# A change to a kernel

A Trainium2 kernel in Tile. Each change is traced through the code before it is run; then its result is given, and at the end why.

## The inputs

From the reference program:

~~~python
D_MODEL = 1024
BATCH = 1
SEQ = 256
DEPTH = 2
GRID_W = 64
MEM_LEN = 256
HEAD_DIM = 64
Q_BLOCK = 128
ROPE_THETA = 10000.0
LN_EPS = 1e-5
RMS_EPS = 1e-6
NA_HEADS = 4
NA_ROWS = 8
NA_COLS = 16
GQA_HEADS = 8
GQA_KV_HEADS = 2
GQA_GROUP = GQA_HEADS // GQA_KV_HEADS
MLA_HEADS = 4
MLA_Q_RANK = 256
MLA_KV_RANK = 128
MLA_NOPE = 64
MLA_ROPE = 32
MLA_V = 64
N_BRANCH = 3
A_WIDTH = NA_HEADS * HEAD_DIM
B_WIDTH = GQA_HEADS * HEAD_DIM
C_WIDTH = MLA_HEADS * MLA_V
IN_SPLITS = (A_WIDTH, A_WIDTH, A_WIDTH,
             B_WIDTH, GQA_KV_HEADS * HEAD_DIM, GQA_KV_HEADS * HEAD_DIM,
             MLA_Q_RANK, MLA_KV_RANK, MLA_ROPE,
             N_BRANCH * D_MODEL)
IN_COLS = sum(IN_SPLITS)
MEM_HEADS = 4
MEM_HEAD_DIM = D_MODEL // MEM_HEADS
D_FF = ((8 * D_MODEL // 3 + 127) // 128) * 128
N_EXPERTS = 8
TOP_K = 2
N_DENSE = (DEPTH + 1) // 2
N_MOE = DEPTH // 2
ALPHA = (2 * DEPTH) ** 0.25
BETA = (8 * DEPTH) ** -0.25
ATT_HEADS = D_MODEL // HEAD_DIM
MAX_REACH = 2048
def setup_inputs(seed=0):
    out = dict(first_inputs(seed))
    for name, value in second_inputs(seed + 1).items():
        if name != "x":
            out[name + "_2"] = value
    return out
def setup_inputs(seed=0):
    import zlib
    import numpy as np
    out = dict(_drawn_inputs(seed))
    spreads = {}
    factors = {'na_rpb': 2.83,
     'gqa_q_norm': 8.0,
     'gqa_k_norm': 8.0,
     'mla_q_norm': 4.377,
     'mla_kv_norm': 3.814,
     'ssm_a_re_2': 200.0,
     'ssm_glu_b_2': 8.0,
     'ssm_a_im_2': 30.76,
     'ssm_log_dt_2': 34.648,
     'ssm_b_re_2': 42.792,
     'ssm_b_im_2': 42.856,
     'ssm_c_re_2': 43.44,
     'ssm_c_im_2': 42.568}
    for name, (base, spread) in spreads.items():
        noise = np.random.default_rng([zlib.crc32(name.encode()), seed]).standard_normal(out[name].shape)
        drawn = base * np.exp(spread * noise) if base else spread * noise
        out[name] = jnp.asarray(drawn.astype(out[name].dtype))
    for name, factor in factors.items():
        out[name] = (out[name] * factor).astype(out[name].dtype)
    return out
~~~

## The kernel

This version passes the check below. Parts that the changes do not touch are left out, as marked.

~~~python
import math
from contextlib import ExitStack, contextmanager, nullcontext
import numpy as np
import concourse.bass as bass
import concourse.tile as tile
from concourse import mybir
from concourse.bass import ds, ts
F32 = mybir.dt.float32
F32R = mybir.dt.float32r
I32 = mybir.dt.int32
BF16 = mybir.dt.bfloat16
AF = mybir.ActivationFunctionType
# ... lines 13 to 15 left out
P = 128
T = 256
D = 1024
DEPTH = 2
ALPHA = (2 * DEPTH) ** 0.25
LN_EPS = 1e-5
RMS_EPS = 1e-6
D_FF = 2816
NE = 8
NEG = -1e30
RAW, WHL, LNF = 6, 4, 2
QB = "naqk"
MSHARE, ESHARE = 0, 3
# ... lines 29 to 41 stand in the diff
XR, RR = 4, 2
ER, EX, EL, EY = 3, 1, 5, 24
EARLY = ([(0, i) for i in range(4, 9)] + [(ER, i) for i in range(5)] + [(EL, 0), (EL, 1)],
# ... lines 45 to 50 stand in the diff
    return nc.vector
HT = 128
C_LNG, C_LNB = 0, 56
C_MQ, C_MKV = 112, 116
C_PRE = 118
C_PSC = 134
C_D, C_GB = 150, 154
C_N = 158
class Cat:
    def __init__(self, *xs):
        self.at = [(x, k) for x in xs for k in range(x[0].shape[1])]
    def __getitem__(self, i):
        return _CatPart(self, i)
class _CatPart:
    def __init__(self, cat, i):
        self.cat, self.i = cat, i
    def __getitem__(self, key):
        x, k = self.cat.at[key[1]]
        return x[self.i][(key[0], k) + tuple(key[2:])]
class Net:
    def __init__(self, ctx, tc, I):
        self.tc, self.nc, self.I = tc, tc.nc, I
        nc = self.nc
        E = ctx.enter_context
# ... lines 75 to 80 left out
        self.sm = E(tc.tile_pool(name="sm", bufs=2))
# ... lines 82 to 84 left out
        self.turn = self.share = self.spare = 0
        self.after = None
        self.step = None
        self.ring, self.ringat = None, -1
        self.cst = {}
        for n in ("ident", "pp"):
# ... lines 91 to 94 left out
        self.pp = self.cst["pp"]
    @contextmanager
    def phase(self, name):
        with self.tc.tile_pool(name=name, bufs=1, reuse_waits="tile") as p:
# ... lines 99 to 101 left out
    def mmps(self, name="ps", tag="ps"):
        return self.pm.tile([P, 512], F32, tag=tag, name=name, bufs={"ps": 3, "sc": 2, "pv": 1}[tag])
    def tps(self, name="tp"):
        return self.pt.tile([P, 512], F32, tag="tp", name=name)
    def bcast(self, row, n, tag, bufs=1):
        t = self.keep.tile([P, n], F32, tag=tag, name=tag, bufs=bufs)
        self.rowload(t, row)
        return t
    def rsqrt(self, out, var, n, eps, scale=1.0):
        v = self.nc.vector
        ve = self.sm.tile([P, n], F32, tag="rs_v", name="rs_v", bufs=3)
        t = self.sm.tile([P, n], F32, tag="rs_t", name="rs_t", bufs=3)
        v.tensor_scalar(ve, var, scale, eps, op0=ALU.mult, op1=ALU.add)
# ... lines 115 to 136 left out
    def wtile(self, src, name="w"):
# ... lines 138 to 145 left out
        after = None
        if self.spare or self.share and self.turn % self.share == 0:
            sub, after = nc.gpsimd, self.after if self.spare else None
            self.spare = max(0, self.spare - 1)
        queue = self.tc.issue_after(after.ins) if after else nullcontext()
        H = self.wh.tile([P, kb, n], F32R, tag="wh", name=f"{name}_h")
        L = self.wl.tile([P, kb, n], F32R, tag="wl", name=f"{name}_l")
        if isinstance(raw, list):
            parts = [(raw[a], a, a + 1) for a in range(kb)]
        else:
            step = max(1, 1024 // n)
            parts = [(raw[:, a:min(kb, a + step)], a, min(kb, a + step)) for a in range(0, kb, step)]
        for r, a, b in parts:
            nc.scalar.copy(H[:, a:b], r)
            with queue:
                sub.tensor_tensor(L[:, a:b], r, H[:, a:b].bitcast(F32), op=ALU.subtract)
        return H, L
    def split(self, src, H, L, scale=None):
        nc = self.nc
        if scale is None:
            ins = nc.scalar.copy(H, src)
            nc.vector.tensor_tensor(L, src, H.bitcast(F32), op=ALU.subtract)
        else:
            ins = nc.scalar.activation(H, src, AF.Copy, scale=scale)
            nc.vector.scalar_tensor_tensor(L, src, scale, H.bitcast(F32), op0=ALU.mult, op1=ALU.subtract)
        return ins
    def mm3(self, ps, sH, sL, mH, mL, first, last, skip=False):
        mm = self.nc.tensor.matmul
        mm(ps, sH, mH, start=first, stop=False, skip_group_check=skip)
        mm(ps, sL, mH, start=False, stop=False, skip_group_check=skip)
        mm(ps, sH, mL, start=False, stop=last, skip_group_check=skip)
    def xT(self, kb, tag, bufs=1):
# ... lines 178 to 180 left out
        H = pool.tile([P, kb, T], F32R, tag=tag + "h", name=tag + "h", bufs=bufs)
        L = pool.tile([P, kb, T], F32R, tag=tag + "l", name=tag + "l", bufs=bufs)
        return H, L
    def lin_tok(self, x, w, c0, n, evac, name="w", tag="ps", lag=False):
        xH, xL = x[0], x[1]
        kb = w.shape[0] // P
        steps = list(range(0, kb, 2))
        ps = [self.mmps(tag=tag) for _ in range(2)]
        tail = steps[-WHL:] if lag else []
        late = []
        def go(h, a, H, L):
            for k in range(a, min(kb, a + 2)):
                self.mm3(ps[h][:, :n], xH[:, k, ts(h, P)], xL[:, k, ts(h, P)], H[:, k - a], L[:, k - a],
                         k == 0, k == kb - 1)
        for a in steps:
            H, L = self.wtile(w[a * P:min(kb, a + 2) * P, c0:c0 + n], name)
            go(0, a, H, L)
            if a in tail:
                late.append((1, a, H, L))
            else:
                go(1, a, H, L)
        if lag:
            evac(0, ps[0][:, :n])
        for q in late:
            go(*q)
        for h in range(1 if lag else 0, 2):
            evac(h, ps[h][:, :n])
    def lin_tok_pair(self, x, w, evac):
        for c in range(2):
            self.lin_tok(x, w, 512 * c, 512, evac(c), name="wpo", tag=("ps", "sc")[c], lag=(c == 1))
    def lin_feat(self, x, w, c0, n, evac, name="w", tag="ps"):
        for c in range(0, n, 2 * P):
            ps = self.mmps(tag=tag)
            self.feat_mm(x, w, c0 + c, [ps[:, ts(i, T)] for i in range(2)], name, bank=True)
            for i in range(2):
                evac(c // P + i, ps[:, ts(i, T)])
    def feat_mm(self, x, w, c0, outs, name="w", bank=False):
        n = len(outs) - 1
        kb = w.shape[0] // P
        for a in range(0, kb, 4):
            b = min(kb, a + 4)
            H, L = self.wtile(w[a * P:b * P, c0:c0 + P * len(outs)], name)
# ... lines 223 to 226 left out
    def transpose_to(self, src, x, k0, half, nblk, gcol=None, bcol=None, scale=None):
        nc = self.nc
        xH, xL = x
        for a in range(0, nblk, 4):
# ... lines 231 to 237 left out
            if gcol is None:
                self.split(src3, hh, ll, scale)
            elif bcol is None:
                for k in range(a, b):
                    self.evacuated = self.split(src3[:, k - a], hh[:, k - a], ll[:, k - a], gcol[:, k:k + 1])
            else:
                f = self.sm.tile([P, 4, P], F32, tag="lnf", name="lnf", bufs=LNF)
                for k in range(a, b):
                    g, o = gcol[:, k:k + 1], bcol[:, k:k + 1]
                    if k - a < 3:
                        self.evacuated = nc.scalar.activation(f[:, k - a], src3[:, k - a], AF.Identity, scale=g,
# ... lines 249 to 252 left out
                nc.vector.tensor_tensor(ll, f[:, :b - a], hh.bitcast(F32), op=ALU.subtract)
# ... lines 254 to 256 left out
    def ln_stats(self, r, st=None):
        v = self.nc.vector
        mv = self.sm.tile([P, 2], F32, tag="ln_mv", name="ln_mv")
        rs = self.sm.tile([P, 1], F32, tag="ln_rs", name="ln_rs")
        nb = self.sm.tile([P, 1], F32, tag="ln_nb", name="ln_nb")
        if st is None:
            st = self.sm.tile([P, 2, 6], F32, tag="ln_st", name="ln_st")
# ... lines 264 to 268 left out
    def ln_scale(self, r, rs, nb):
        self.nc.scalar.activation(r[:, :512], r[:, :512], AF.Identity, scale=rs, bias=nb)
        self.nc.vector.tensor_scalar(r[:, 512:], r[:, 512:], rs, nb, op0=ALU.mult, op1=ALU.add)
    def layer_norm(self, r, idx, half, x):
        _, rs, nb = self.ln_stats(r)
        self.ln_scale(r, rs, nb)
        self.transpose_to(r, x, 0, half, 8, self.pp[:, C_LNG + 8 * idx:], self.pp[:, C_LNB + 8 * idx:])
# ... lines 276 to 284 left out
    def rowload(self, t, row):
        src = bass.AP(tensor=row.tensor, offset=row.offset, ap=[[0, P], [1, t.shape[-1]]])
        self.nc.sync.dma_start(t, src)
    def rtile(self):
        return self.keep.tile([P, D], F32, tag="rt", name="rt", bufs=2)
    def new_h(self):
        return [self.keep.tile([P, D], F32, tag=f"h{t}", name=f"h{t}", bufs=1) for t in range(2)]
# ... lines 292 to 301 left out
    def residual_sum(self, x, w, mid=None):
# ... lines 303 to 308 left out
        for c in range(2):
            self.lin_tok(x, w, c * 512, 512, evac(c), name="wres", lag=(c == 1))
# ... lines 311 to 321 left out
        ps = self.mmps("sc", "sc")
# ... lines 323 to 327 left out
    def att_probs(self, ps, scale, bias=None, pr=None):
# ... lines 329 to 331 left out
        mx = self.sm.tile([P, 2], F32, tag="mx", name="mx", bufs=4)
        ng = self.sm.tile([P, 2], F32, tag="ng", name="ng", bufs=4)
        sm = self.sm.tile([P, 2], F32, tag="sm", name="sm", bufs=4)
        src = ps.rearrange("p (i k) -> p i k", k=T)
        if bias is not None:
            for i in range(2):
                v.tensor_tensor_reduce(pr[:, i], src[:, i], bias[:, i], scale, -3e38, op0=ALU.add, op1=ALU.max,
                                       accum_out=mx[:, i:i + 1])
            src, scale = pr, 1.0
        else:
            v.tensor_reduce(mx, src, axis=AX.X, op=ALU.max)
        v.tensor_scalar(ng, mx, -scale, None, op0=ALU.mult)
        for i in range(2):
            nc.scalar.activation(pr[:, i], src[:, i], AF.Exp, scale=scale, bias=ng[:, i:i + 1],
                                 accum_out=sm[:, i:i + 1])
        v.reciprocal(sm, sm)
        for i in range(2):
            NRM(nc).tensor_scalar(pr[:, i], pr[:, i], sm[:, i:i + 1], None, op0=ALU.mult)
        return pr
    def att_pT(self, pr, causal=False):
# ... lines 352 to 357 left out
        if causal:
            nc.scalar.copy(pT[:, 0], tp[:, :T])
            nc.scalar.copy(pT[:, 1, P:], tp[:, T + P:])
        else:
            nc.scalar.copy(pT, tp.rearrange("p (k q) -> p k q", q=T))
        return pT
    def att_pv(self, vs, pTs, causal=False):
        ps = self.mmps("pv", "pv")
# ... lines 366 to 374 left out
    def rope(self, dst, src, cos, sin, half, tmp):
# ... lines 376 to 380 left out
        t1, t2 = tmp[:, 0], tmp[:, 1]
        v.tensor_tensor(t1, a, s, op=ALU.mult)
        v.tensor_tensor(t2, b, s, op=ALU.mult)
        v.tensor_tensor(dst[:, :, :half], a, c, op=ALU.mult)
        v.tensor_tensor(dst[:, :, half:], b, c, op=ALU.mult)
        v.tensor_tensor(dst[:, :, :half], dst[:, :, :half], t2, op=ALU.subtract)
# ... lines 387 to 392 left out
    def hybrid(self, x, l):
        nc, v, act = self.nc, self.nc.vector, self.act
        I = self.I
# ... lines 396 to 401 left out
        gn = self.sm.tile([P, 2, 64], F32, tag="gqan", name="gqan", bufs=1)
        for i, n in enumerate(("gqa_q_norm", "gqa_k_norm")):
            row = I[n][l]
            nc.sync.dma_start(gn[:, i], bass.AP(tensor=row.tensor, offset=row.offset, ap=[[0, P], [1, 64]]))
        z = [act.tile([P, 1440], F32, tag=f"z{t}", name=f"z{t}") for t in range(2)]
        def ev(c0, n):
            def f(t, ps):
                if n > 256:
                    nc.scalar.copy(z[t][:, c0:c0 + n // 2], ps[:, :n // 2])
                    nc.vector.tensor_copy(z[t][:, c0 + n // 2:c0 + n], ps[:, n // 2:])
                else:
                    nc.scalar.copy(z[t][:, c0:c0 + n], ps)
            return f
        self.lin_tok(x, w, 1536, 416, ev(1024, 416), name="wc")
        cx = self.xT(3, "cx")
        for t in range(2):
            cz = z[t][:, 1024:1408]
            ss = self.sm.tile([P, 2], F32, tag="css", name="css")
            rr = self.sm.tile([P, 2], F32, tag="crr", name="crr")
            sq = act.tile([P, 256], F32, tag="scrA", name="csq")
            nc.scalar.activation(sq, cz[:, :256], AF.Square, scale=1.0 / 16, accum_out=ss[:, 0:1])
            nc.scalar.activation(sq[:, :128], cz[:, 256:], AF.Square, scale=128 ** -0.5, accum_out=ss[:, 1:2])
# ... lines 424 to 426 left out
            self.transpose_to(cz, cx, 0, t, 2, gcol=self.pp[:, C_MQ + 2 * l:])
            self.transpose_to(cz[:, 256:], cx, 2, t, 1, gcol=self.pp[:, C_MKV + l:])
        qkT = act.tile([P, 4, T], F32, tag="naqk", name="naqk")
        self.lin_feat(x, w, 0, 512, lambda b, ps: nc.scalar.mul(qkT[:, b], ps, 0.125 if b < 2 else 1.0), name="wna")
# ... lines 431 to 433 left out
        def ev_q(t, ps):
            nc.scalar.copy(qc[t], ps.rearrange("p (h d) -> p h d", d=96))
        def ev_kv(t, ps):
            p4 = ps.rearrange("p (h c d) -> p h c d", c=2, d=64)
            nc.scalar.copy(kc[t][:, :, :64], p4[:, :, 0])
            nc.vector.tensor_copy(vc[t], p4[:, :, 1])
        self.lin_tok((cx[0][:, :2], cx[1][:, :2]), I["mla_w_uq"][l], 0, 384, ev_q, name="wuq")
        self.lin_tok((cx[0][:, 2:], cx[1][:, 2:]), I["mla_w_ukv"][l], 0, 512, ev_kv, name="wukv")
        qcT = act.tile([96, 4, T], F32, tag="qcT", name="qcT")
        kcT = act.tile([96, 4, T], F32, tag="kcT", name="kcT")
        for t in range(2):
# ... lines 445 to 449 left out
            for src, dst in ((qc[t], qcT), (kc[t], kcT)):
# ... lines 451 to 453 left out
                nc.scalar.copy(dst[:, :, ts(t, P)], tp[:96].rearrange("p (b q) -> p b q", q=P))
        self.lin_tok(x, w, 512, 512, ev(0, 512), name="wb")
        self.lin_tok(x, w, 1024, 512, ev(512, 512), name="wb")
        yT = self.xT(8, "x")
        def attend(pairs, y0, scale, bias=None):
            def finish(b, hs, pTs):
                o = self.att_pv([vv for _, _, vv in hs], pTs)
                self.split(o, yT[0][:, y0 + b], yT[1][:, y0 + b])
            for b, hs in enumerate(pairs):
                pTs = []
                for i, (q, k, _) in enumerate(hs):
                    pr = None
                    if bias is not None:
                        pr = act.tile([P, 2, T], F32, tag="pr", name="nab", bufs=4)
                        nc.sync.dma_start(pr, bias[2 * b + i].rearrange("(t q) k -> q t k", q=P))
                    pTs.append(self.att_pT(self.att_probs(self.att_scores([q], [k]), scale, pr, pr)))
                finish(b, hs, pTs)
# ... lines 471 to 476 left out
        attend(na, 0, 1.0, I["nab"][l])
        qb = act.tile([P, 4, T], F32, tag=QB, name="qb")
        kb = act.tile([P, T], F32, tag="kb", name="kb")
        for t in range(2):
            qk = z[t][:, 256:896].rearrange("p (h d) -> p h d", d=64)
            sq = act.tile([P, 10, 64], F32, tag="scrA", name="gsq")
            ss = self.sm.tile([P, 10], F32, tag="gss", name="gss")
            rr = self.sm.tile([P, 10], F32, tag="grr", name="grr")
            nc.scalar.activation(sq, qk, AF.Square)
# ... lines 486 to 496 left out
            nc.scalar.copy(qb[:, :, ts(t, P)], tp.rearrange("p (b q) -> p b q", q=P))
            tp = self.tps()
            nc.tensor.transpose(tp[:, :P], qr[:, 8:10, :].rearrange("p h d -> p (h d)"), self.ident)
            nc.scalar.copy(kb[:, ts(t, P)], tp[:, :P])
# ... lines 501 to 503 left out
        attend([[gq(2 * b), gq(2 * b + 1)] for b in range(4)], 2, 0.125)
        ml = [[(qcT[:, 2 * b + i], kcT[:, 2 * b + i], [vc[t][:, 2 * b + i] for t in range(2)]) for i in range(2)]
              for b in range(2)]
        attend(ml, 6, 96 ** -0.5)
        gt, mg, mx = {}, [], []
        def gates(br, c):
            for t in range(2):
                gt[br, c, t] = act.tile([P, 512], F32, tag=f"gt{t}", name=f"gt{t}", bufs=3)
            self.lin_tok(x, w, 1952 + 1024 * br + 512 * c, 512,
                         lambda t, ps: nc.scalar.activation(gt[br, c, t], ps, AF.Tanh, scale=0.5), name="wg")
        def project(br, nm, k0, kn, c):
# ... lines 515 to 521 left out
            self.lin_tok((yT[0][:, k0:k0 + kn], yT[1][:, k0:k0 + kn]), I[nm][l], 512 * c, 512, ev_p, name="wp")
# ... lines 523 to 530 left out
        for br in BRO:
# ... lines 532 to 534 left out
            for c in range(2):
                project(br, nm, k0, kn, c)
                if br == BRO[2]:
                    for t in range(2):
                        self.transpose_to(mg[t][:, ts(c, 512)], mx, 4 * c, t, 4, scale=0.5)
                more(1)
        return mx
    def mem_x(self, tag):
        x = self.xT(8, tag)
        m = self.act.tile([P, 2, D], F32, tag="mraw", name="mraw")
        self.nc.sync.dma_start(m, self.I["mem"].rearrange("(t p) c -> p t c", p=P))
        for t in range(2):
            self.transpose_to(m[:, t], x, 0, t, 8)
        return x
    def memory_k(self, l, memx, part):
        if part == 0:
            self.kmT = self.kvp.tile([P, 8, T], F32, tag="kmT", name="kmT")
        k = self.kmT
        self.lin_feat(memx, self.I["mem_wkv"][l], 256 * part, 256,
                      lambda b, ps: self.nc.scalar.copy(k[:, 2 * part + b], ps), name="wmk")
    def memory_v(self, l, memx, c):
        if c == 0:
            self.vm = self.kvp.tile([P, 2, D], F32, tag="vm", name="vm")
        vm = self.vm
        self.lin_tok(memx, self.I["mem_wkv"][l], D + 512 * c, 512,
                     lambda t, ps: self.nc.scalar.copy(vm[:, t, ts(c, 512)], ps), name="wmv")
    def memory_attention(self, x, l, memx):
        nc, act = self.nc, self.act
        I = self.I
        self.spare = SP[0]
        self.memory_v(l, memx, 0)
        self.spare = 0
        qT = act.tile([P, 8, T], F32, tag="qmT", name="qmT")
        self.lin_feat(x, I["mem_wq"][l], 0, D, lambda b, ps: nc.scalar.copy(qT[:, b], ps), name="wmq")
        yT = self.xT(8, "x")
        pTs = [self.att_pT(self.att_probs(self.att_scores([qT[:, 2 * h + j] for j in range(2)],
                                                          [self.kmT[:, 2 * h + j] for j in range(2)]), 1.0 / 16))
               for h in range(4)]
        self.memory_v(l, memx, 1)
        for h in range(4):
            ps = self.mmps("pv", "pv")
            for j in range(2):
                for kb in range(2):
                    nc.tensor.matmul(ps[:, ts(j, T)], self.vm[:, kb, h * 256 + j * P:h * 256 + j * P + P],
                                     pTs[h][:, kb], start=(kb == 0), stop=(kb == 1))
            self.split(ps.rearrange("p (j q) -> p j q", q=T), yT[0][:, 2 * h:2 * h + 2], yT[1][:, 2 * h:2 * h + 2])
        return yT
    def ffn(self, x, l):
        nc, act = self.nc, self.act
        w = self.I["ffn_w_gu"][0]
        hid = self.xT(22, "hid")
        for c in range(11):
            pss = [self.mmps("gu"), self.mmps("gu", "sc")]
            for i in range(2):
                self.feat_mm(x, w, D_FF * i + 256 * c, [ps[:, ts(i, T)] for ps in pss], "wgu")
            for j, ps in enumerate(pss):
                s = self.sm.tile([P, T], F32, tag="sil", name="sil", bufs=2)
                nc.scalar.activation(s, ps[:, :T], AF.Silu)
                nc.vector.tensor_tensor(s, s, ps[:, T:], op=ALU.mult)
                self.split(s, hid[0][:, 2 * c + j], hid[1][:, 2 * c + j])
        return self.residual(hid, self.I["ffn_w_down"][0], 3 + 3 * l)
    def moe_setup(self, idx):
# ... lines 597 to 607 left out
        for i, c in enumerate((C_LNG, C_LNB)):
            col = self.pp[:, c + 8 * idx:c + 8 * idx + 8].unsqueeze(2).to_broadcast([P, 8, NE])
            v.tensor_tensor(self.rgb[:, :, i], rr, col, op=ALU.mult)
        ps = self.mmps("rsum", "pv")
# ... lines 612 to 616 left out
    def prefetch(self, part):
        nc, act = self.nc, self.act
        if part == 0:
# ... lines 620 to 626 left out
            room += [[self.sm.tile([P, 512], F32, tag="lnf", name="early", bufs=LNF) for _ in range(2)]]
# ... lines 628 to 631 left out
        for (e, i), t in zip(EARLY[part], room):
            c0, a = at[i]
            src = self.I["moe_w_gu"][0, e][a * P:(a + 2) * P, c0:c0 + 512]
            if isinstance(t, list):
# ... lines 636 to 642 left out
    def logits(self, r, c):
# ... lines 644 to 648 left out
        for t in range(2):
# ... lines 650 to 655 left out
            nc.scalar.copy(f[:, a:a + 4], tp.rearrange("p (k q) -> p k q", q=P))
# ... lines 657 to 660 left out
    def route(self, r):
# ... lines 662 to 669 left out
        for t in range(2):
            rs, nb = self.stats[t]
            c = self.sm.tile([P, NE], F32, tag="rlc", name="rlc")
# ... lines 673 to 687 left out
        ps = self.mmps("pos", "pv")
# ... lines 689 to 700 left out
    def gates(self):
# ... lines 702 to 707 left out
        v.tensor_tensor(self.gate, lg, mx.unsqueeze(2).to_broadcast(sh), op=ALU.subtract)
# ... lines 709 to 713 left out
    def experts(self, acc, base, pairs):
# ... lines 715 to 721 left out
        for e0 in pairs:
# ... lines 723 to 728 left out
            for f in range(8):
# ... lines 730 to 736 left out
                for i in range(2):
                    self.split(ps[:, ts(i, P)], xg[i][0][:, f], xg[i][1][:, f])
            for i in range(2):
                self.expert(e0 + i, xg[i], pt[:, :, i], acc)
    def expert(self, e, xg, pt, acc):
# ... lines 742 to 751 left out
        nc.scalar.copy(ps_, tp[:, :256].rearrange("p (t s) -> p t s", s=P))
        gs = self.sm.tile([P, 1], F32, tag="gslot", name="gslot", bufs=2)
        v.tensor_copy(gs, tp[:, 256:257])
        hid = [act.tile([P, 22, P], F32R, tag=f"eh{q}", name=f"eh{q}") for q in "hl"]
        for c in range(6):
            n = min(512, D_FF - 512 * c)
            pa, pg = self.mmps("ea"), self.mmps("eg", "sc")
            for ps, c0 in ((pa, 512 * c), (pg, D_FF + 512 * c)):
                for a in range(0, 8, 2):
                    H, L = self.wtile(wgu[a * P:(a + 2) * P, c0:c0 + n], "we")
# ... lines 762 to 767 left out
            if self.step and e in SSMAT and c in SSMC:
                self.step(ins)
# ... lines 770 to 773 left out
            self.split(tp[:, :n].rearrange("p (k t) -> p k t", t=P), hid[0][:, 4 * c:4 * c + nb],
                       hid[1][:, 4 * c:4 * c + nb])
        py = [self.mmps("ey"), self.mmps("ey", "sc")]
        for c in range(2):
            for a in range(0, 22, 2):
                H, L = self.wtile(wd[a * P:(a + 2) * P, ts(c, 512)], "wd")
# ... lines 780 to 783 left out
            self.split(py[c], yh, yl, gs)
# ... lines 785 to 789 left out
    def moe(self, x, w, idx, between, after):
# ... lines 791 to 802 left out
        hs = [self.keep.tile([P, 2, D], F32R, tag="x" + q, name="hs" + q, bufs=2) for q in "hl"]
# ... lines 804 to 807 left out
        for t in range(2):
            for c in range(2):
                sl = ts(c, 512)
                h = self.h[t][:, sl]
                with self.tc.issue_after(self.anchor.ins):
# ... lines 813 to 815 left out
                    self.split(h, self.hs[0][t][:, sl], self.hs[1][t][:, sl])
        with self.tc.issue_after(self.anchor.ins):
            self.gates()
        for t in range(2):
            nc.scalar.activation(self.h[t], self.h[t], AF.Copy, scale=ALPHA)
# ... lines 821 to 827 left out
        self.spare, self.after = SPARE, ins
        steps = between()
        self.step = lambda ins: self.behind(ins, steps)
# ... lines 831 to 833 left out
        self.share, self.step, self.after, self.ring = 0, None, None, None
# ... lines 835 to 838 left out
        for w, c0, a in after[:RAW]:
            src = w[a * P:(a + 2) * P, c0:c0 + 512]
            ahead[src.tensor.name, src.offset] = self.fetch(src, "we")
        n = nc.values_load(self.cmax[0:1, 0:1], min_val=0, max_val=T)
        with self.tc.If(n > P):
            main = self.rawpool, self.rawat
            self.rawpool, self.rawat = self.keep, dict(tag="rt", bufs=2)
# ... lines 846 to 853 left out
    def moe_norm(self, idx, l):
        nc, v, act = self.nc, self.nc.vector, self.act
        g, b = (act.tile([P, D], F32, tag=f"xg{q}", name=f"xg{q}", bufs=3) for q in "hl")
# ... lines 857 to 859 left out
        for i, c in enumerate((C_LNG, C_LNB)):
            v.tensor_tensor(gp[:, i], self.pp[:, c + 8 * idx:c + 8 * idx + 8],
                            self.pp[:, C_PRE + 8 * l:C_PRE + 8 * l + 8], op=ALU.mult)
# ... lines 863 to 871 left out
    def rms_scale(self, tmp, after):
# ... lines 873 to 875 left out
        ss = self.sm.tile([P, 2], F32, tag="pn_s", name="pn_s")
        rs = act.tile([P, 2], F32, name="pn_r")
        for t in range(2):
            with self.tc.issue_after(after.ins):
                nc.scalar.activation(self.rtile(), self.h[t], AF.Square, accum_out=ss[:, t:t + 1])
        self.rsqrt(rs, ss, 2, RMS_EPS, 1.0 / D)
        ps = self.tps("row")
# ... lines 883 to 886 left out
        row = act.tile([P, T], F32, name="rrow")
        nc.scalar.copy(row, ps[:, :T])
        return rs, row
    def post_norm(self, x, w, l, out=None):
# ... lines 891 to 893 left out
        ss = [self.sm.tile([P, 2], F32, tag="po_s", name="po_s") for t in range(2)]
        def ev(c):
            def f(t, ps):
                j = self.sm.tile([P, 512], F32, tag="lnf", name="sqj", bufs=LNF)
                nc.scalar.activation(j, ps, AF.Square, accum_out=ss[t][:, c:c + 1])
# ... lines 899 to 902 left out
                rs = self.sm.tile([P, 1], F32, tag="po_r", name="po_r")
                self.rsqrt(rs, ss[t][:, 0:1], 1, RMS_EPS, 1.0 / D)
# ... lines 905 to 912 left out
    def pre_norm(self, l):
        x = self.xT(8, "x")
        for t in range(2):
            self.transpose_to(self.h[t], x, 0, t, 8, self.pp[:, C_PRE + 8 * l:])
# ... lines 917 to 922 left out
    def exp_parts(self, x, n, name):
# ... lines 924 to 929 left out
        v.tensor_scalar(k, xx, math.log2(math.e), m, op0=ALU.mult, op1=ALU.add)
# ... lines 931 to 933 left out
        self.horner(q, f, [1.0 / math.factorial(i) for i in range(8, 0, -1)])
# ... lines 935 to 940 left out
    def ssm_prepare(self):
        nc, v, act = self.nc, self.nc.vector, self.act
        I = self.I
# ... lines 944 to 947 left out
        def tt(o, a, b, op):
            v.tensor_tensor(o, a, b, op=op)
            return o
# ... lines 951 to 956 left out
        tt(xr, ar, dt, ALU.mult)
        tt(th, ai, dt, ALU.mult)
# ... lines 959 to 963 left out
        tt(em, q, s, ALU.mult)
        v.tensor_scalar(s, s, -1.0, None, op0=ALU.add)
        tt(em, em, s, ALU.add)
# ... lines 967 to 970 left out
        c3 = 2 * math.pi - c1 - c2
        k, tr = small("ss_k"), small("ss_tr")
        v.tensor_scalar(k, th, 1 / (2 * math.pi), m, op0=ALU.mult, op1=ALU.add)
# ... lines 974 to 978 left out
        v.tensor_scalar(ph, tr, 1 / (2 * math.pi), 3072.0, op0=ALU.mult, op1=ALU.add)
# ... lines 980 to 983 left out
        v.tensor_scalar(pl, pl, 1 / (2 * math.pi), None, op0=ALU.mult)
# ... lines 985 to 987 left out
        tt(h2, hf, hf, ALU.mult)
        F = math.factorial
# ... lines 990 to 997 left out
        tt(re, re, ct, ALU.add)
        tt(im, im, self.decay, ALU.mult)
        yield
        nr, kr, ki = small("ss_nr"), small("ss_kr"), small("ss_ki")
        tt(nr, ar, ar, ALU.mult)
        tt(t1, ai, ai, ALU.mult)
        tt(nr, nr, t1, ALU.add)
        v.reciprocal(nr, nr)
        tt(kr, re, ar, ALU.mult)
        tt(t1, im, ai, ALU.mult)
        tt(kr, kr, t1, ALU.add)
        tt(kr, kr, nr, ALU.mult)
        tt(ki, im, ar, ALU.mult)
        tt(t1, re, ai, ALU.mult)
        tt(ki, ki, t1, ALU.subtract)
        tt(ki, ki, nr, ALU.mult)
        self.cmat = rot.tile([P, 2, 16, 32], F32, tag="ssck", name="ssck")
        for p0 in range(0, 16, 8):
            yield
            q8 = slice(p0, p0 + 8)
            B = [P, 8, 32]
# ... lines 1019 to 1023 left out
            c0, c1 = self.cmat[:, 0, q8], self.cmat[:, 1, q8]
            tt(c0, cm[0], krb, ALU.mult)
            tt(t5, cm[1], kib, ALU.mult)
            tt(c0, c0, t5, ALU.subtract)
            tt(t5, cm[0], kib, ALU.mult)
            tt(c1, cm[1], krb, ALU.mult)
            v.scalar_tensor_tensor(c1, c1, -1.0, t5, op0=ALU.mult, op1=ALU.subtract)
        W = HT + 1
        iot = act.tile([P, W], F32, tag="ssio", name="ssio")
        nc.sync.dma_start(iot, I["iota256"][:, :W])
        self.rot = rot.tile([P, 2, 16, W], F32, tag="rot", name="rot")
        for q4 in range(0, 16, 2):
            yield
            B = [P, 2, W]
            it = iot.unsqueeze(1).to_broadcast(B)
# ... lines 1039 to 1055 stand in the diff
    def ssm(self, u):
        nc, v, act = self.nc, self.nc.vector, self.act
        mm, g = nc.tensor.matmul, SSE(nc)
        NH = T // HT
        B = [P, 2 * NH, HT]
        zs = []
        for po in range(4):
            del zs[:]
            for pq in range(4):
                p = 4 * po + pq
                rows = slice(32 * pq, 32 * pq + 32)
                ps = self.mmps("bu", "sc")
                for j in range(2):
                    mm(ps[:, ts(j, T)], self.bmat[rows, po, j], u[rows, po], start=True, stop=True,
# ... lines 1070 to 1079 left out
                g.tensor_tensor(m1[:, 1], m1[:, 1], m2[:, 0], op=ALU.subtract)
                r = self.decay[:, p:p + 1].to_broadcast([P, HT])
                init = [0.0, 0.0]
                for h in range(NH):
                    if h:
                        ini = self.sm.tile([P, 2], F32, tag="sini", name="sini")
# ... lines 1086 to 1092 left out
                    for j in range(2):
                        v.tensor_tensor_scan(z[:, j, ts(h, HT)], r, m1[:, j, ts(h, HT)], init[j],
                                             op0=ALU.mult, op1=ALU.add)
                v.tensor_tensor(q1, qz, c, op=ALU.mult)
                g.tensor_tensor(q2, qz, s, op=ALU.mult)
                g.tensor_tensor(m1[:, 0], m1[:, 0], m2[:, 1], op=ALU.subtract)
                g.tensor_tensor(m1[:, 1], m1[:, 1], m2[:, 0], op=ALU.add)
                zs.append(m1)
                if pq < 3:
                    yield
            ps = self.mmps("sy", "pv")
            for j in range(2):
# ... lines 1105 to 1112 stand in the diff
        (self.nc.gpsimd if PSIL else self.nc.vector).tensor_tensor(dst, ps, row, op=ALU.mult)
        self.nc.scalar.activation(s, dst, AF.Tanh, scale=0.5)
        self.nc.vector.scalar_tensor_tensor(dst, s, 1.0, dst, op0=ALU.add, op1=ALU.mult)
    def causal_probs(self, pr, q, k, scale, bias):
        nc, v = self.nc, self.nc.vector
        ps = self.mmps("sc", "sc")
        nc.tensor.matmul(ps[:, :P], q[:, :P], k[:, :P], start=True, stop=True)
        nc.tensor.matmul(ps[:, P:3 * P], q[:, P:], k, start=True, stop=True)
        mx, ng, sm = (self.sm.tile([P, 2], F32, tag=n, name=n, bufs=4) for n in ("mx", "ng", "sm"))
        cols = [slice(0, P), slice(P, 3 * P)]
        parts = [pr[:, c] for c in cols]
        for i, c in enumerate(cols):
            v.tensor_tensor_reduce(pr[:, c], ps[:, c], bias[:, c], scale, -3e38, op0=ALU.add, op1=ALU.max,
                                   accum_out=mx[:, i:i + 1])
        v.tensor_scalar(ng, mx, -1.0, None, op0=ALU.mult)
        for i, a in enumerate(parts):
            nc.scalar.activation(a, a, AF.Exp, bias=ng[:, i:i + 1], accum_out=sm[:, i:i + 1])
        v.reciprocal(sm, sm)
        for i, a in enumerate(parts):
            nc.scalar.activation(a, a, AF.Copy, scale=sm[:, i:i + 1])
        return pr
    def causal_pT(self, pr):
# ... lines 1135 to 1138 left out
        self.nc.scalar.copy(pT, tp[:, :3 * P])
        return pT
    def causal_pv(self, vs, pTs):
        ps = self.mmps("pv", "pv")
# ... lines 1143 to 1147 left out
        return ps[:, :T]
    def even(self, x):
        nc, v, act = self.nc, self.nc.vector, self.act
        I = self.I
        w = I["even_w_in_2"][0]
        self.epool = act
        rs, row = self.rms_scale(("pT", 4), self.evacuated)
        re = self.load_tok("rope_e", pool=act)
        bias = act.tile([P, 3 * P], F32, name="dil_bias")
        nc.sync.dma_start(bias, I["dil_bias"])
        y = act.tile([P, 4, T], F32, tag="su", name="su")
        qkT = [act.tile([P, 8, T], F32, tag=n, name=n) for n in ("eqT", "ekT")]
# ... lines 1160 to 1166 stand in the diff
            z = [self.rtile(), self.rtile()]
            for c in range(2):
                self.lin_tok(x, w, D * i + 512 * c, 512, scaled(lambda t: z[t][:, ts(c, 512)]), name="weq")
                between[c]()
            for t in range(2):
                h3 = z[t].rearrange("p (h d) -> p h d", d=64)
                tmp = act.tile([P, 2, 16, 8], F32, tag="etmp", name="etmp")
                self.rope(h3[:, :, :16], h3[:, :, :16], re[:, t, :8], re[:, t, 8:], 8, tmp)
                for a in range(0, 8, 4):
                    tp = self.tps()
                    for b in range(4):
                        nc.tensor.transpose(tp[:, ts(b, P)], z[t][:, ts(a + b, P)], self.ident)
                    nc.scalar.copy(qkT[i][:, a:a + 4, ts(t, P)], tp.rearrange("p (b q) -> p b q", q=P))
        def gate(b, ps):
            ga[b] = act.tile([P, T], F32, tag="ega", name="ega", bufs=2)
            self.silu2(ga[b], ps, row)
        def attend(b):
            pr = self.rtile()
            pTs = [self.causal_pT(self.causal_probs(pr[:, 512 * i:512 * i + 3 * P],
                                                    *(a[64 * i:64 * i + 64, b] for a in qkT), 0.125, bias))
                   for i in range(2)]
            if b % 2 == 0:
                self.lin_feat(x, w, 3072 + P * b, 256, lambda i, ps: gate(b + i, ps), name="wega")
            o = self.causal_pv([[vv[:, t, 64 * (2 * b + i):64 * (2 * b + i) + 64] for t in range(2)]
                                for i in range(2)], pTs)
            m = self.sm.tile([P, T], F32, tag="sil", name="sil", bufs=2)
            (nc.gpsimd if PGA else v).tensor_tensor(m, o, ga[b], op=ALU.mult)
            self.split(m, mx[0][:, b], mx[1][:, b], 0.5)
        self.share, self.spare = ESHARE, 4
        with self.phase("ssm"):
            self.bmat = self.act.tile([P, 4, 2, P], F32, tag="ssb", name="ssb")
            nc.sync.dma_start(self.bmat, I["ssm_b"])
            pairs = self.ssm(y)
            def step(n):
                for _ in range(n):
                    next(pairs, None)
            def state():
                self.lin_feat(x, w, 4096, 512, lambda b, ps: v.tensor_tensor(y[:, b], ps, row, op=ALU.mult), name="weu")
            qk(0, [state, lambda: step(ESTEP[0])])
            qk(1, [lambda: step(ESTEP[0])] * 2)
# ... lines 1207 to 1229 stand in the diff
                s = self.sm.tile([P, T], F32, tag="sil", name="sil", bufs=2)
                nc.scalar.activation(s, ps, AF.Tanh, scale=0.5, bias=hb[:, b:b + 1])
                v.scalar_tensor_tensor(s, s, 1.0, y[:, b], op0=ALU.add, op1=ALU.mult)
                v.tensor_tensor(s, s, gs[:, b], op=ALU.mult)
                self.split(s, smx[0][:, b], smx[1][:, b], 0.125)
            for b in range(ESTEP[4], 8):
                attend(b)
            self.lin_feat(gx, I["ssm_glu_w_2"][0], 0, 512, glu, name="wglu")
            self.share = 0
            self.post_norm(Cat(mx, smx), I["even_w_out_2"][0], 0)
    def odd(self, x, out):
        nc, v, act = self.nc, self.nc.vector, self.act
        I = self.I
# ... lines 1243 to 1245 left out
        self.spare, self.share = SP[3], OSHARE
        rs, row = self.rms_scale(("pn", 5), self.evacuated)
# ... lines 1248 to 1250 left out
        def pool(b, ps):
# ... lines 1252 to 1255 left out
            v.tensor_tensor(u[:, Z:], ps, row, op=ALU.mult)
# ... lines 1257 to 1262 left out
            m = self.sm.tile([P, T], F32, tag="sil", name="pmx", bufs=2)
            v.scalar_tensor_tensor(m, cur[:, Z:], 1.0 / win, u[:, Z:], op0=ALU.mult, op1=ALU.subtract)
            v.tensor_tensor(m[:, :win], cur[:, Z:Z + win], inv[:, g, :win], op=ALU.mult)
            v.tensor_tensor(m[:, :win], m[:, :win], u[:, Z:Z + win], op=ALU.subtract)
            self.split(m, mixed[0][:, b], mixed[1][:, b])
        self.lin_feat(x, w, 0, 2048, pool, name="wou")
        gs = act.tile([P, 16, T], F32, tag="ogs", name="ogs")
        self.lin_feat(x, w, 2048, 2048, lambda b, ps: self.silu2(gs[:, b], ps, row), name="wog")
        yx = self.xT(16, "oy")
        for g in range(4):
            def ev(b, ps, g=g):
                b = 4 * g + b
                s = self.sm.tile([P, T], F32, tag="sil", name="sil", bufs=2)
                v.scalar_tensor_tensor(s, ps, self.pp[:, C_PSC + b:C_PSC + b + 1], gs[:, b],
                                       op0=ALU.mult, op1=ALU.mult)
                self.split(s, yx[0][:, b], yx[1][:, b], 0.5)
            self.lin_feat((mixed[0][:, 4 * g:4 * g + 4], mixed[1][:, 4 * g:4 * g + 4]), I["pool_w_2"][0, g], 0, 512,
                          ev, name="wpl")
        self.post_norm(yx, I["odd_w_out_2"][0], 1, out)
    def run(self, out):
        I = self.I
        with self.phase("kv") as self.kvp:
            with self.phase("start"):
                memx = self.mem_x("x")
                x = self.embed()
                for i in range(4):
                    self.memory_k(0, memx, i)
            for l in range(DEPTH):
                with self.phase(f"hyb{l}"):
                    x = self.hybrid(x, l)
                with self.phase(f"mem{l}"):
                    memx = self.mem_x("mem")
                    self.spare = SPW
                    x = self.residual(x, I["w_out"][l], 1 + 3 * l)
                    self.spare = 0
                    with self.phase("matt"):
                        x = self.memory_attention(x, l, memx)
                    if l == 0:
                        x = self.residual(x, I["mem_wo"][l], 2)
                        self.spare = SP[1]
                        for i in range(2):
                            self.memory_k(1, memx, i)
                        self.spare = 0
                        with self.phase("ffn"):
                            x = self.ffn(x, l)
                        self.spare = SP[2]
                        for i in range(2, 4):
                            self.memory_k(1, memx, i)
                        self.spare = 0
        with self.phase("rot") as self.rotp:
            with self.phase("moe"):
                w = I["even_w_in_2"][0]
                self.moe(x, I["mem_wo"][1], 5, self.ssm_prepare, [(w, c, a) for c in (0, 512) for a in range(0, 8, 2)])
                x = self.moe_norm(6, 0)
            with self.phase("even"):
                self.even(x)
        with self.phase("odd"):
            self.odd(self.pre_norm(1), out)
def tile_kernel(tc, I, out):
    with ExitStack() as ctx:
        Net(ctx, tc, I).run(out)
def layout(inputs):
    f = np.float32
    a = {n: np.ascontiguousarray(v) for n, v in inputs.items()}
    I = {n: a[n] for n in (
        "w_in", "gqa_q_norm", "gqa_k_norm", "mla_w_uq", "mla_w_ukv", "w_proj_a", "w_proj_b", "w_proj_c", "w_out",
        "mem_wq", "mem_wkv", "mem_wo", "ffn_w_gu", "ffn_w_down", "moe_router", "moe_w_gu", "moe_w_down",
# ... lines 1330 to 1336 left out
    lng = np.concatenate([a["emb_ln_g"][None], a["ln_g"].reshape(6, D)])
    lnb = np.concatenate([a["emb_ln_b"][None], a["ln_b"].reshape(6, D)])
    I["lng"], I["lnb"] = lng, lnb
    I["pp"] = np.ascontiguousarray(np.concatenate([cols(v) for v in (
# ... lines 1341 to 1343 left out
    c0 = np.clip(c - 8, 0, 48)
    ok = (c[None, :] >= c0[:, None]) & (c[None, :] < c0[:, None] + 16)
# ... lines 1346 to 1373 left out
    mult = (dl <= 128).astype(int) + (dl % 4 == 0) + (dl % 16 == 0)
    mult = np.where(dl >= 0, mult, 0)
# ... lines 1376 to 1378 left out
    I["inv_count"] = np.broadcast_to(
        np.stack([1.0 / np.minimum(tt_ + 1, w) for w in (2, 4, 8, 16)]).astype(f), (P, 4, 16)).copy()
# ... lines 1381 to 1385 left out
    I["tri"] = np.broadcast_to(tri.reshape(-1), (P, 2 * NE * NE)).copy()
    I["iota128"] = np.broadcast_to(np.arange(P, dtype=f), (P, P)).copy()
    I["iota256"] = np.broadcast_to(np.arange(T, dtype=f), (P, T)).copy()
    return {n: np.ascontiguousarray(v) for n, v in I.items()}
def kernel(**inputs):
    import concourse.bacc as _bacc
    from concourse.bass_utils import run_bass_kernel_spmd as _run
    inputs = {n: np.asarray(v) for n, v in inputs.items()}
    nc = _bacc.Bacc("TRN2", target_bir_lowering=False, num_devices=1)
    arrays, I = {}, {}
    for n, v in layout(inputs).items():
        arrays[f"in_{n}_dram"] = v
        I[n] = nc.dram_tensor(f"in_{n}_dram", v.shape, mybir.dt.from_np(v.dtype), kind="ExternalInput").ap()
    out = nc.dram_tensor("out_0_dram", (1, T, D), F32, kind="ExternalOutput").ap()
# ... lines 1400 to 1403 left out
~~~

## The check

Each version is built for the chip and then run in the instruction-level simulator with its race detector on. The run must end, and the outputs must be finite and agree with the reference within bounds. A version can fail by a data race, a semaphore race, a deadlock, NaN or inf, wrong values, a read of memory that it has not written, or a refusal by the build. The simulator fills memory that was never written with NaN and refuses most reads of bytes that still belong to an earlier tile. Tile gives a tile its slot at its first write; tiles of one tag take their slots in the order in which the code first writes them, while other ready work may be reordered; a deadlock over slots is found when the kernel is built. The race detector takes semaphore waits and drains, with what follows from them, as order. Queue order serves between TensorE's matmuls and transposes, except in the row-tile case below; on another engine it does not order a compute instruction's write after an earlier compute instruction's read, whatever the distance. It also counts as data races, when nothing orders them, two engines on one PSUM bank and 32-partition quadrant, reads included; two matmuls from different row tiles of one tiling mode into one bank and quadrant; and two Pool instructions in which different Q7 cores both read or both write the same 16 partitions, the cores being counted from each operand's start partition. A wait on an engine's compute instruction covers its earlier compute instructions. Most reads of SBUF or PSUM bytes last written under another tensor's name are refused, padding included.

## Change 1, to the kernel above

~~~diff
--- before.py
+++ after.py
@@ -29,13 +29,15 @@
 OSHARE = 0
 PGA = False
 PSIL = False
-ESTEP = (2, 2, 2, 1, 6)
+ESTEP = (2, 2, 2, 1, 5)
 OPOOL = (1, 4)
 SPARE = 4
 BRO = (0, 2, 1)
 SPW = 4
 ADDP = (1,)
 PQ1 = False
+GXW = 4
+GSAT = (4, 5)
 SP = (4, 4, 4, 6)
 SSMAT = (1, 2, 3, 4, 5, 6, 7)
 SSMC = (1, 4)
@@ -45,6 +47,8 @@
          [(EX, 16), (EX, 17), (0, EY)])
 def AFF(nc):
     return nc.gpsimd
+def ROTE(nc):
+    return nc.vector
 def SSE(nc):
     return nc.gpsimd
 def NRM(nc):
@@ -1039,17 +1043,19 @@
             phb, plb = (a[:, q4:q4 + 2].unsqueeze(2).to_broadcast(B) for a in (ph, pl))
             f = act.tile(B, F32, tag="ssc0", name="ssf")
             g = act.tile(B, F32, tag="ssc1", name="ssg")
-            tt(f, it, phb, ALU.mult)
-            v.tensor_scalar(g, f, m, -m, op0=ALU.add, op1=ALU.add)
-            tt(f, f, g, ALU.subtract)
-            tt(g, it, plb, ALU.mult)
-            tt(f, f, g, ALU.add)
+            rv = ROTE(nc)
+            rt = lambda o, a, b, op: rv.tensor_tensor(o, a, b, op=op)
+            rt(f, it, phb, ALU.mult)
+            rv.tensor_scalar(g, f, m, -m, op0=ALU.add, op1=ALU.add)
+            rt(f, f, g, ALU.subtract)
+            rt(g, it, plb, ALU.mult)
+            rt(f, f, g, ALU.add)
             for j, off in ((1, 0.0), (0, 0.25)):
                 if off:
-                    v.tensor_scalar(f, f, off, None, op0=ALU.add)
-                v.tensor_scalar(g, f, m, -m, op0=ALU.add, op1=ALU.add)
-                tt(g, f, g, ALU.subtract)
-                v.tensor_scalar(g, g, 0.4999999, -0.4999999, op0=ALU.min, op1=ALU.max)
+                    rv.tensor_scalar(f, f, off, None, op0=ALU.add)
+                rv.tensor_scalar(g, f, m, -m, op0=ALU.add, op1=ALU.add)
+                rt(g, f, g, ALU.subtract)
+                rv.tensor_scalar(g, g, 0.4999999, -0.4999999, op0=ALU.min, op1=ALU.max)
                 nc.scalar.activation(self.rot[:, j, q4:q4 + 2], g, AF.Sin, scale=2 * math.pi)
         self.nsin = rot.tile([P, 16], F32, name="nsin")
         v.tensor_scalar(self.nsin, self.rot[:, 1, :, HT], -1.0, None, op0=ALU.mult)
@@ -1105,8 +1111,14 @@
                 for pq in range(4):
                     mm(ps[32 * pq:32 * pq + 32, :T], self.cmat[:, j, 4 * po + pq], zs[pq][:, j],
                        start=(j == 0), stop=(j == 1), skip_group_check=True, tile_position=(0, 32 * pq))
-            v.scalar_tensor_tensor(u[:, po], u[:, po], self.pp[:, C_D + po:C_D + po + 1], ps[:, :T],
-                                   op0=ALU.mult, op1=ALU.add)
+            y = u[:, po]
+            v.scalar_tensor_tensor(y, y, self.pp[:, C_D + po:C_D + po + 1], ps[:, :T], op0=ALU.mult, op1=ALU.add)
+            t2 = self.sm.tile([P, T], F32, tag="sil", name="sg", bufs=2)
+            nc.scalar.activation(t2, y, AF.Square)
+            v.tensor_scalar(t2, t2, 0.044715, 1.0, op0=ALU.mult, op1=ALU.add)
+            v.tensor_tensor(t2, t2, y, op=ALU.mult)
+            nc.scalar.activation(t2, t2, AF.Tanh, scale=math.sqrt(2 / math.pi))
+            v.scalar_tensor_tensor(y, t2, 1.0, y, op0=ALU.add, op1=ALU.mult)
             yield
     def silu2(self, dst, ps, row):
         s = self.sm.tile([P, T], F32, tag="sil", name="sil", bufs=2)
@@ -1160,7 +1172,7 @@
         vv = act.tile([P, 2, D], F32, tag="ev", name="ev")
         gs = act.tile([P, 4, T], F32, tag="egs", name="egs")
         mx = self.xT(8, "x")
-        ga, done = {}, []
+        ga = {}
         def scaled(dst):
             return lambda t, ps: nc.scalar.activation(dst(t), ps, AF.Copy, scale=rs[:, t:t + 1])
         def qk(i, between):
@@ -1207,23 +1219,25 @@
             for c in range(2):
                 self.lin_tok(x, w, 2 * D + 512 * c, 512, scaled(lambda t: vv[:, t, ts(c, 512)]), name="wev")
                 step(ESTEP[1])
-            self.lin_feat(x, w, 4608, 512, lambda b, ps: self.silu2(gs[:, b], ps, row), name="wegs")
+            def gate_s(i):
+                self.lin_feat(x, w, 4608 + 256 * i, 256, lambda b, ps: self.silu2(gs[:, 2 * i + b], ps, row),
+                              name="wegs")
+            for i in range(2):
+                if GSAT[i] < 0:
+                    gate_s(i)
             step(ESTEP[2])
-            for b in range(8):
-                if b < ESTEP[4]:
-                    attend(b)
-                    step(ESTEP[3])
+            for b in range(ESTEP[4]):
+                attend(b)
+                for i in range(2):
+                    if GSAT[i] == b:
+                        gate_s(i)
+                step(ESTEP[3])
             step(16)
         with self.phase("glu"):
             smx = self.xT(4, "smx")
-            t2 = self.act.tile([P, 4, T], F32, tag="sg", name="sg")
-            nc.scalar.activation(t2, y, AF.Square)
-            v.tensor_scalar(t2, t2, 0.044715, 1.0, op0=ALU.mult, op1=ALU.add)
-            v.tensor_tensor(t2, t2, y, op=ALU.mult)
-            nc.scalar.activation(t2, t2, AF.Tanh, scale=math.sqrt(2 / math.pi))
-            v.scalar_tensor_tensor(y, t2, 1.0, y, op0=ALU.add, op1=ALU.mult)
             gx = self.xT(4, "sgx")
-            self.split(y, gx[0], gx[1], 0.5)
+            for b in range(0, 4, GXW):
+                self.split(y[:, b:b + GXW], gx[0][:, b:b + GXW], gx[1][:, b:b + GXW], 0.5)
             hb = self.sm.tile([P, 4], F32, tag="ghb", name="ghb", bufs=1)
             v.tensor_scalar(hb, self.pp[:, C_GB:C_GB + 4], 0.5, None, op0=ALU.mult)
             def glu(b, ps):
~~~

### Trace

1. The hunks, in the diff's order.
   - Constants: `ESTEP` becomes `(2, 2, 2, 1, 5)`. `GXW = 4` and `GSAT = (4, 5)` are new.
   - `ROTE(nc)` is new and returns `nc.vector`.
   - `ssm_prepare`: the rotation table arithmetic goes through `rv` and `rt`. The tiles written in its loop are `ssc0`, `ssc1` and `self.rot`.
   - `ssm`: after the write of `u[:, po]`, five instructions per `po` are added on a new `[P, T]` tile of pool `sm`, tag `sil`, bufs 2.
   - `even`: `ga, done = {}, []` becomes `ga = {}`.
   - `even`, phase `ssm`: the one `lin_feat` of 512 columns at 4608, which filled `gs`, becomes `gate_s(i)` of 256 columns, called under `GSAT`. The attention loop runs `range(ESTEP[4])`.
   - `even`, phase `glu`: the whole-tile `t2` of tag `sg` and its five instructions go. The split of `y` runs in steps of `GXW`.

2. `ROTE`. Does the engine of any instruction change? Before, `tt` called `v.tensor_tensor` with `v = nc.vector`; now `rt` calls `rv.tensor_tensor` with `rv = nc.vector`. Operands and the order of instructions are the same: `f` from `it` and `phb`, then `g`, then `f`, and so on. The lambda is rebuilt in each trip of `q4`, and `rv` always has the same value. Nothing that is emitted differs.

3. `ga, done`. Is `done` still used? The printed lines of `even` have `ga[b]` in `gate` and in `attend`, and no `done`. Lines 1160 to 1166 and 1207 to 1229 stand in the diff, and apart from the removed `ga, done = {}, []` none of them names it. This closes.

4. The moved gelu. The old code applied Square, `0.044715·+1`, times `y`, Tanh and `(t+1)·y` to the whole of `y`. The new code does the same on `u[:, po]`, a `[P, 256]` slice, and `u` is the `y` that `even` passes in `self.ssm(y)`.
   - Does any later `po` need the old value? The reads of `u` that are printed are `u[rows, po]` in the matmul and the update `y, y, C_D, ps`, both of the same `po`. For `po = 0` both come before the gelu; for `po = 1` the slice is another. The same holds for `po = 3`.
   - Lines 1070 to 1079 and 1086 to 1092 are left out, so a further use of `u` there is not seen.
   - Operands: `t2` and `y` are SBUF float32, and both VectorE inputs start at partition 0, so the start-quadrant rule of the Trainium skill's VectorE page is met. `ps` is read only by the `scalar_tensor_tensor` that already read it, as its one PSUM tensor input.

5. Slots of tag `sil`, bufs 2. Does the new tile make a cycle? `t2` is first written by the Square and last read by the last `scalar_tensor_tensor`, all inside one `po` and before `yield`. The generator does not pause while `t2` is live.
   - The other `sil` tiles of phase `ssm`, `s` in `silu2` and `m` in `attend`, are also written and read to the end in consecutive lines. In `attend`, `m` is written after `o` and consumed by `self.split`.
   - None of these consumers awaits a later `sil` tile. The requested size is `[P, 256]` float32, 1024 bytes, the same as the existing tiles of this tag, so the slot does not grow. No slot cycle follows.

6. How many steps does the generator need? Each `po` yields after `pq` 0, 1 and 2 and once at its end: four, so 16 in all. The calls are `step(2)` once in `qk(0)`, twice in `qk(1)`, twice in the `wev` loop, once as `ESTEP[2]`, and then five of 1. That makes 2 + 4 + 4 + 2 + 5 = 17, and then `step(16)`. All 16 pieces run inside phase `ssm`. The gelu of `po = 3` is emitted before its last yield, which the sixteenth `next` reaches. So `y` is complete before phase `glu`.

7. The split of `y`. `range(0, 4, GXW)` with `GXW = 4` gives `b = 0` only, and the slice `0:4` is the full tile of `gx`. The destination and the scale 0.5 are as before.

8. `ega`, tag with bufs 2, over the new attention split. `attend(0)` makes `ga[0]` and `ga[1]`, `attend(2)` makes 2 and 3, `attend(4)` makes 4 and 5. In phase `ssm`, `b` runs 0 to 4; `attend(5)`, `attend(6)` and `attend(7)` follow in phase `glu` through `for b in range(ESTEP[4], 8)`. `ga[5]` is held across the phase boundary.
   - Is its tile still alive? `act` was bound at the top of `even` as `self.act` of phase `even`, and `gate` uses that `act`, so the tile does not belong to the `ssm` pool. `attend(6)` then takes the slots of `ga[4]` and `ga[5]`, whose last reads are in `attend(4)` and `attend(5)`, earlier in the code. This closes.

9. Who fills `gs`? The tile is `gs = act.tile([P, 4, T], F32, tag="egs", name="egs")`, four blocks of `T`. `gate_s(i)` writes `gs[:, 2 * i + b]`. `lin_feat` with `n = 256` makes one trip, `c = 0`, and calls `evac(0)` and `evac(1)`.
   - So `gate_s(0)` fills blocks 0 and 1 from columns 4608 to 4863, and `gate_s(1)` would fill blocks 2 and 3 from columns 4864 to 5119.

10. When are they called? The first loop, `if GSAT[i] < 0`, tests 4 and 5 and calls neither. The second test, `if GSAT[i] == b`, sits in `for b in range(ESTEP[4])`.
    - Trip `b = 0`: 4 == 0 and 5 == 0 are both false.
    - Trip `b = 2`: both false.
    - Trip `b = 4`, the last because `ESTEP[4]` is 5: 4 == 4 holds, so `gate_s(0)` runs; 5 == 4 is false.
    - There is no trip `b = 5`. Can another call exist? The loop for 5 to 7 in phase `glu` reads `for b in range(ESTEP[4], 8):` / `attend(b)` and has no `gate_s`. So `gate_s(1)` is never emitted.

11. Are blocks 2 and 3 read? `glu` is the evacuation of `lin_feat(gx, I["ssm_glu_w_2"][0], 0, 512, glu, ...)`, so `b` takes 0, 1, 2, 3. It does `v.tensor_tensor(s, s, gs[:, b], op=ALU.mult)`. At `b = 2` it reads 1024 bytes per partition of `egs` that no instruction has written under that name, and at `b = 3` the next 1024.
    - The slot was given at the write of block 0. The remaining half holds whatever lay there: NaN if never written, or bytes of an earlier phase's tile, a read that the simulator refuses.
    - Both are a read of memory that this tile never had written. No schedule avoids it, since the writer does not exist.

12. Weighing. The `sil` slots, the step count, the split of `y`, the `ega` slots and `ROTE` all close on printed lines, and the moved gelu does as far as its lines are printed. The one fault is the missing `gate_s(1)`: `GSAT[1]` is 5 while the loop's last index is 4. It is certain on every schedule. NaN in the output would only be a consequence of the unwritten read, so the read comes first. The forecast is a read of unwritten or foreign bytes in `gs[:, 2]`.

Verdict before the run: it reads memory that it has not written, or goes out of bounds (chance of passing: 2 in 100).

### Result

The version read memory that it had not written, or went out of bounds.

~~~text
RuntimeError: Attempt to read data for sbuf tensor egs_24474 (id: 4816) accessed memory that's potentially conflicting with
  - ehl_15428 (line 759, 
~~~

## Trying a fix

Steps 9 to 11 found it: `egs_24474` (id 4816) is `gs`, whose blocks 2 and 3 lack `gate_s(1)`. `ehl_15428`, line 759, is `expert`'s `hid`, the earlier owner; the message is cut there. The `glu` phase's attention loop must test `GSAT` too, keeping both new constants.

~~~diff
--- before.py
+++ after.py
@@ -1249,4 +1249,7 @@
             for b in range(ESTEP[4], 8):
                 attend(b)
+                for i in range(2):
+                    if GSAT[i] == b:
+                        gate_s(i)
             self.lin_feat(gx, I["ssm_glu_w_2"][0], 0, 512, glu, name="wglu")
             self.share = 0
~~~

`gate_s(0)` runs after `attend(4)` and `gate_s(1)` after `attend(5)`, so all four blocks of `gs` are written once before `glu` reads them. `gs` belongs to phase `even`, and `x` and `row` are still used by `attend(6)`, so the later call finds them alive. No tag or space is added. The remaining risk is a fault in the moved gelu that the first one hid, in lines left out of `ssm`; it looks small. Chance of passing: 90 in 100.

The patched version passed the check.

The run confirms that the missing call was the fault; the patched version was not run on a chip. It cures the fault: blocks 2 and 3 are computed before `glu` reads them. All of the change is kept. `gate_s(1)` now comes after `step(16)`, but neither call stands among the state steps: twelve calls of `next` come before the attention loop, and the trip `b = 3` makes the sixteenth, so all pieces are emitted before `gate_s(0)`. A value of 8 or more in `GSAT` would still lose a call without notice.

## Why change 1 failed

The rule that decides the case is the check's: most reads of SBUF or PSUM bytes last written under another tensor's name are refused, and this one was. Before the change, one `lin_feat` of 512 columns at 4608 stood outside the attention loop and filled all four blocks of `gs`, whatever value `ESTEP[4]` had.

On a chip, by the code, half the gate would be stale data multiplied into the result: wrong values (not run).

The trace in hindsight. Right, by the real cause. Step 10 decided it, and step 9 says which two blocks were lost. Step 11 allowed NaN or another tile's bytes; the message settles it as the latter. Recounted: step 6's 17 calls before `step(16)` and its 16 yields hold, as do step 5's 1024 bytes and step 8's `ga[5]` held across the phase boundary. Step 4 rested in part on lines left out inside `ssm`. The failing run stopped at `egs` and left that part open; the patched version keeps the moved gelu and passes, so no fault of it showed in the check. The trace named no second fault, and none appeared.

To carry over. When a producer is moved under a test such as `GSAT[i] == b` inside a loop whose bound is another constant, check that every value is served, by a loop whose range holds it or by a separate test such as `GSAT[i] < 0`, and that the calls made cover every block the consumer reads. Where a second loop carries on the same index and a value can fall in its range, it needs the same test.
